# A change to a kernel

A Trainium2 kernel in Tile for eight cores. Each change is traced through the code before it is run; then its result is given, and at the end why.

## The inputs

From the reference program:

~~~python
D_MODEL = 1024
BATCH = 1
SEQ = 128
DEPTH = 2
DEC_BATCH = 1
DEC_SEQ = 1024
PAST_LEN = 128
GRID_W = 64
EPS = 1e-6
D_A = 512
SHORT_K = 3
EMB_DIM = 33
FILT_ORDER = 64
DECAY_TARGET = 1e-2
FAST_DECAY_PCT = 0.3
SLOW_DECAY_PCT = 1.5
MIN_DECAY = math.log(DECAY_TARGET) / SLOW_DECAY_PCT
MAX_DECAY = math.log(DECAY_TARGET) / FAST_DECAY_PCT
N_HEADS_B = 8
Q_RANK = 256
KV_RANK = 256
NOPE_DIM = 64
ROPE_DIM = 32
V_DIM = 64
ROPE_BASE = 10000.0
D_B = N_HEADS_B * V_DIM
QK_DIM = NOPE_DIM + ROPE_DIM
ATTN_SCALE = 1.0 / math.sqrt(QK_DIM)
Q_BLOCK = 128
D_C = 1024
N_GROUPS_C = 8
G_C = D_C // N_GROUPS_C
N_EVEN = (DEPTH + 1) // 2
N_ODD = DEPTH // 2
IN_E = 4 * D_A + Q_RANK + KV_RANK + ROPE_DIM + D_B
SPLIT_E = [3 * D_A, 4 * D_A, 4 * D_A + Q_RANK, 4 * D_A + Q_RANK + KV_RANK, 4 * D_A + Q_RANK + KV_RANK + ROPE_DIM]
kernel_name = 'hybrid_hyena_mla_fnet_prefix_step'
~~~

The reference program's inputs, by name, type and shape, before any split over the cores:

~~~text
x_prompt: bfloat16 [1, 128, 1024]
x_sample: bfloat16 [1, 1024, 1024]
c: bfloat16 [1, 1024]
cache_ckv: bfloat16 [1, 1, 128, 256]
cache_krope: bfloat16 [1, 1, 128, 32]
c_ctx: bfloat16 [1024]
norm_g: bfloat16 [2, 1024]
w_mod: bfloat16 [2, 1024, 3072]
b_mod: bfloat16 [2, 3072]
w_in_e: bfloat16 [1, 1024, 3104]
conv_w: bfloat16 [1, 3, 1536]
conv_b: bfloat16 [1, 1536]
filt_w1: bfloat16 [1, 33, 64]
filt_b1: bfloat16 [1, 64]
filt_w2: bfloat16 [1, 64, 64]
filt_b2: bfloat16 [1, 64]
filt_w3: bfloat16 [1, 64, 1024]
hyena_skip: bfloat16 [1, 512]
q_norm_g: bfloat16 [1, 256]
kv_norm_g: bfloat16 [1, 256]
w_uq: bfloat16 [1, 256, 768]
w_ukv: bfloat16 [1, 256, 1024]
w_out_e: bfloat16 [1, 1024, 1024]
w_in_o: bfloat16 [1, 1024, 2048]
fnet_w: bfloat16 [1, 8, 128, 128]
w_out_o: bfloat16 [1, 1024, 1024]
final_g: bfloat16 [1024]
~~~

## The kernel

This version passes the check below. Parts that the changes do not touch are left out, as marked.

~~~python
import math
import numpy as np
from concourse import mybir
import concourse.bass as bass
BF = mybir.dt.bfloat16
FH = mybir.dt.float16
F32 = mybir.dt.float32
ALU = mybir.AluOpType
ACT = mybir.ActivationFunctionType
AX = mybir.AxisListType
GROUPS = [list(range(8))]
EPS = 1e-6
SCALE = 1.0 / math.sqrt(96.0)
TWO_PI = 2.0 * math.pi
MESH = ("core_a", "core_b", "hbm")
def input_shard_spec():
    return {
        "x_sample": (None, MESH, None),
        "x_prompt": (None, MESH, None),
        "w_mod": (None, None, MESH),
        "b_mod": (None, MESH),
        "w_uq": (None, None, MESH),
        "w_ukv": (None, None, MESH),
        "fnet_w": (None, MESH, None, None),
    }
def perm128():
    p = np.arange(128)
    return 2 * (p % 64) + p // 64
def perm1024():
    return (128 * np.arange(8)[:, None] + perm128()[None, :]).reshape(-1)
# ... lines 31 to 48 left out
    def put(name, arr):
        arr = np.asarray(arr, dtype=np.float64)
        full = np.zeros((128, arr.shape[1]))
        full[: arr.shape[0]] = arr
        off[name] = (sum(a.shape[1] for a in cols), arr.shape[1])
        cols.append(full)
# ... lines 55 to 76 left out
    sg = np.array([-1.0, 1.0])[None, None, :, None]
# ... lines 78 to 111 left out
def kernel(tc, ins, outs):
    nc = tc.nc
    ins = {k: v[tuple(slice(None) for _ in v.shape)] for k, v in ins.items()}
    T = const_tables()
    off = T["off"]
    d_dct = nc.inline_tensor(T["dct"], name="k_dct")
    d_fseq = nc.inline_tensor(T["fseq"], name="k_fseq")
    d_blob = nc.inline_tensor(T["blob"], name="k_blob")
    d_ident = nc.inline_tensor(T["ident"], name="k_ident")
    d_rope = nc.inline_tensor(T["rope"], name="k_rope")
    d_z = nc.inline_tensor(T["z"], name="k_z")
    d_core = nc.inline_tensor(T["core"], name="k_core")
    pid_s = nc.sync.partition_id()
    with tc.tile_pool(name="sb", bufs=1) as sb, tc.tile_pool(
        name="ps", bufs=2, space=bass.MemoryType.PSUM
    ) as pp:
        def psB(shape, dt=F32, name="pB"):
            return pp.tile(shape, dt, name=name, tag="B", bufs=4)
        def psM(shape, dt=F32, name="pM"):
            return pp.tile(shape, dt, name=name, tag="M", bufs=4)
        CHAINS = (
            "woe oall", "dct opall", "xall0 woo0", "xall1 woo1", "wlat fseq0", "lall fseq1",
            "wmod0 mall1", "mall0 x_e", "wmod1 x_o", "farg0 farg1 on", "turn0 turn1 dft_k fo_p", "latTp onesf",
            "xT vx xa", "xh_s0 qT payu", "xh_p0 va payg", "hown sg gotu", "junk xg gotg", "z uA yT",
            "h1f uB wr yT1", "hd x1c sv xf", "habs thg ya thg1", "core x0c yRo", "vxT fo_s",
            "eo sq_e sq_o", "xs vxr t1_ks t1_s", "xp t2_ks t2_s", "hp0 ue", "cm_ks yRe", "cm_s sg1",
            "h2 dft_v PQ", "wz od", "lats latp dg1", "t1_kp t1_p", "t2_kp t2_p",
        )
        TAGS = {n: f"c{i}" for i, c in enumerate(CHAINS) for n in c.split()}
        def st(shape, dt, name, bufs=None):
            kw = {}
            if name in TAGS:
                kw["tag"] = TAGS[name]
            if bufs:
                kw["bufs"] = bufs
            return sb.tile(shape, dt, name=name, **kw)
        mm = nc.tensor.matmul
        V = nc.vector
        S = nc.scalar
        P = nc.gpsimd
        def after(one, anchor, sync=True):
            tc.add_manual_dep(
                one.ins, anchor.ins.name,
                mybir.DependencyInfo(
                    mybir.DependencyClass.Sync if sync else mybir.DependencyClass.NoSync,
                    mybir.DependencyReason.DATA,
                ),
                reason="order",
            )
            return one
        with tc.manual_schedule():
            wz = st([128, 512], FH, "wz")
            V.memset(wz[:], 0.0)
            dmy = st([128, 1], F32, "dmy")
            V.memset(dmy[:], 0.0)
            vecs = st([16, 128], BF, "vecs")
            vecn = st([24, 128], BF, "vecn")
            ident_t = st([128, 128], FH, "ident")
            xs = st([128, 1024], BF, "xs")
            xp = st([16, 1024], BF, "xp")
            wmod0 = st([128, 8, 384], BF, "wmod0")
            wmod1 = st([128, 8, 384], BF, "wmod1")
            bmod = st([2, 2, 384], BF, "bmod")
            z = st([33, 1152], FH, "z")
            fw1 = st([33, 64], BF, "fw1")
            fw2 = st([64, 64], BF, "fw2")
            fb = st([64, 2], BF, "fb")
            wm = st([128, 8, 320], BF, "wm")
            SY = nc.sync.dma_start
            wmv = ins["w_mod"].rearrange("l (k p) n -> l p k n", p=128)
            win = ins["w_in_e"][0].rearrange("(k p) n -> p k n", p=128)
            def load_wm(i):
                c0 = (512, 0, 1024, 1536, 2592)[i]
                SY(out=wm[:, :, 64 * i : 64 * i + 64], in_=win[:, :, bass.ds(pid_s * 64 + c0, 64)])
            P.dma_start(out=ident_t[:], in_=d_ident[:, :])
            P.dma_start(out=vecs[8:16, :], in_=ins["c_ctx"].rearrange("(k p) -> k p", p=128))
            P.dma_start(out=z[:], in_=d_z[:, :])
            P.dma_start(out=fw1[:], in_=ins["filt_w1"][0])
            P.dma_start(out=fb[:, 0:1], in_=ins["filt_b1"][0].unsqueeze(1))
            P.dma_start(out=fb[:, 1:2], in_=ins["filt_b2"][0].unsqueeze(1))
            P.dma_start(out=fw2[:], in_=ins["filt_w2"][0])
            ident = ident_t[:]
            for par in range(2):
                SY(
                    out=xs[64 * par : 64 * par + 64, :],
                    in_=ins["x_sample"][0].rearrange("(j t) d -> t j d", t=2)[par],
                )
            S.activation(dmy[:], dmy[:], ACT.Tanh)
            nc.scalar.dma_start(out=vecs[0:8, :], in_=ins["c"][0].rearrange("(k p) -> k p", p=128))
            nc.scalar.dma_start(out=xp[:], in_=ins["x_prompt"][0])
            for h in range(2):
                SY(out=wmod0[:, 4 * h : 4 * h + 4], in_=wmv[0][:, 4 * h : 4 * h + 4])
            SY(out=bmod[:], in_=ins["b_mod"].partition_broadcast(2))
            for i in range(3):
                load_wm(i)
            SY(out=vecn[0:16, :], in_=ins["norm_g"].rearrange("l (k p) -> (l k) p", p=128))
            SY(out=vecn[16:24, :], in_=ins["final_g"].rearrange("(k p) -> k p", p=128))
# ... lines 209 to 220 left out
            SIN_S = TWO_PI * (1.0 - 1e-6)
            junk = st([128, 1024], BF, "junk")
            def rstd_from(ss, parts, n, tag):
                r = st([128, n], F32, f"rs_{tag}")
                e = st([128, n], F32, f"re_{tag}")
                P.tensor_tensor(out=e[0:parts], in0=ss, in1=epst[0:parts, 0:1].broadcast_to((parts, n)), op=ALU.add)
                P.tensor_tensor(out=r[0:parts], in0=e[0:parts], in1=mhalf[0:parts, 0:n], op=ALU.pow)
                return r
            def mean_sq(dst, parts, src, n):
                S.activation(junk[0:parts, 0:n], src, ACT.Square, scale=1.0 / math.sqrt(n), accum_out=dst)
            def exchange(pairs, stream):
                with tc.collective(
                    replica_groups=GROUPS, shared_outs=[d for d, *_ in pairs], sems=len(pairs), stream=stream
                ) as cc:
                    incs = [
                        cc.remote_dma_broadcast_einops(d, s_, remote_sem=cc.sems[i], **{how: pat})
                        for i, (d, s_, how, pat) in enumerate(pairs)
                    ]
                    for i, (d, *_) in enumerate(pairs):
                        cc.wait_inc(cc.sems[i], incs[i], acquire=[d])
            def warm(n, cols=512, src=None):
                pw = psM([128, 512])
                for i in range(n):
                    mm(pw[:, 0:cols], lhsT=wz[:, 0:128], rhs=wz[:, 0:cols] if src is None else src, start=True, stop=True)
            ALLG = "R p f -> S p R f"
# ... lines 246 to 294 left out
            def filt_turn(layer, arg):
                turn = st([64, 1152], F32, f"turn{layer}")
                V.tensor_scalar(
                    out=turn[:], in0=arg[:, 0:1152], scalar1=12582912.0, scalar2=12582912.0, op0=ALU.add, op1=ALU.subtract
                )
                V.tensor_tensor(out=arg[:, 0:1152], in0=arg[:, 0:1152], in1=turn[:], op=ALU.subtract)
# ... lines 301 to 304 left out
            def mod_row(l, wmod):
                pm_ = psB([2, 384])
                for k in range(8):
                    mm(pm_[:], lhsT=silc[:, k], rhs=wmod[:, k], start=(k == 0), stop=(k == 7))
                mrow = st([2, 384], FH, f"mrow{l}")
                V.tensor_tensor(out=mrow[:], in0=pm_[:], in1=bmod[:, l], op=ALU.add)
                return mrow
# ... lines 312 to 341 left out
            def mcols(l, mall):
                pc = psB([128, 24, 2])
                for j in range(24):
                    mm(
                        pc[:, j], lhsT=mall[:, j // 3, (j % 3) * 128 : (j % 3) * 128 + 128], rhs=ident[0:2, 0:2],
                        start=True, stop=True,
                    )
                return pc
            def mcols2(l, pc):
                a = st([128, 2, 8], F32, f"ada_a{l}")
                sg_ = st([128, 2, 2, 8], F32, f"ada_s{l}")
                for c in range(2):
                    V.scalar_tensor_tensor(
                        out=a[:, c], in0=pc[:, 8:16, c], scalar=1.0, in1=vT[:, 8 * l : 8 * l + 8],
                        op0=ALU.add, op1=ALU.mult,
                    )
                    a_m = V.tensor_copy(sg_[:, 0, c], pc[:, 0:8, c])
                for c in range(2):
                    V.tensor_copy(sg_[:, 1, c], pc[:, 16:24, c])
                return a, sg_[:, 0], sg_[:, 1], a_m
            pc0 = mcols(0, mall0)
            warm(6)
# ... lines 364 to 367 left out
            for k in range(8):
                if k % 2 == 0:
                    V.tensor_scalar(
                        out=hown[:, k], in0=xT[:, k, 0:128], scalar1=a0[:, 0, k : k + 1], scalar2=s0[:, 0, k : k + 1],
                        op0=ALU.mult, op1=ALU.add,
                    )
            V.tensor_copy(xTr[:, :, 0:128], ptr[:])
# ... lines 375 to 381 left out
            cb = ins["conv_b"][0].rearrange("(g c) -> g c", g=3)
            ch = bass.ds(pid_s * 64, 64)
            after(SY(out=wlat[:, 0:4], in_=win[:, 0:4, 2048:2592]), a_m)
            SY(out=wlat[:, 4:8], in_=win[:, 4:8, 2048:2592])
            SY(out=core[:], in_=d_core[bass.ds(pid_s, 1)].rearrange("o p f -> (o p) f"))
            SY(out=fw3[:], in_=ins["filt_w3"][0].rearrange("k (d c) -> k d c", d=2)[:, :, bass.ds(pid_s * 64, 64)])
            SY(out=qg[:], in_=ins["q_norm_g"][0].partition_broadcast(128))
            SY(out=vb[0:3, 0:64], in_=cw[:, 1, ch])
# ... lines 390 to 393 left out
            SY(out=vb[7:8, 0:64], in_=cb[2:3, ch])
            SY(out=vb[8:9, 0:64], in_=cb[0:1, ch])
            SY(out=vb[9:10, 0:64], in_=ins["hyena_skip"][0:1, ch])
            dct = st([128, 8, 1024], FH, "dct")
            def load_dct(q):
                SY(out=dct[:, 2 * q : 2 * q + 2].rearrange("p b c -> p (b c)"), in_=d_dct[:, 2048 * q : 2048 * q + 2048])
            load_dct(0)
            wuq0 = st([128, 2, 128], BF, "wuq0")
            SY(out=wuq0[:, :, 0:96], in_=ins["w_uq"][0].rearrange("(k p) n -> p k n", p=128))
            wukv = st([128, 2, 128], BF, "wukv")
            SY(out=wukv[:], in_=ins["w_ukv"][0].rearrange("(k p) n -> p k n", p=128))
            load_dct(1)
            cckv = st([128, 256], BF, "cckv")
            SY(out=cckv[:], in_=ins["cache_ckv"][0, 0])
            SY(out=ckr[:, 64:96], in_=ins["cache_krope"][0, 0])
            load_dct(2)
            rope = st([128, 1024], FH, "rope")
            SY(out=rope[:], in_=d_rope[:, :])
            blob = st([128, T["blob"].shape[1]], FH, "blob")
            load_dct(3)
            SY(out=blob[:], in_=d_blob[:, :])
            for i in (3, 4):
                load_wm(i)
            def cst(name):
                o, n = off[name]
                return blob[:, o : o + n]
            def filt_sin():
                for d in range(2):
                    S.activation(
                        h2[:, d, 0:1024].rearrange("p (b t j) -> p b t j", b=8, t=2),
                        arg[:, d : d + 1024].rearrange("p (b j t) -> p b t j", b=8, t=2),
                        ACT.Sin, scale=SIN_S,
                    )
                    S.activation(h2[:, d, 1024:1152], arg[:, 1024 + d : 1152 + d], ACT.Sin, scale=SIN_S)
            hp0 = st([128, 8, 128], FH, "hp0")
            def filt_turn1():
                V.tensor_scalar(
                    out=turn1[:], in0=arg[:, 0:1152], scalar1=12582912.0, scalar2=12582912.0, op0=ALU.add, op1=ALU.subtract
                )
            turn1 = st([64, 1152], F32, "turn1")
            for k in range(8):
                xk = xall[k // 4][:, :, k % 4]
                src_s = xk[:, :, 0:128]
                src_p = xk[:, :, 128:144]
# ... lines 438 to 442 left out
                else:
                    V.tensor_scalar(
                        out=src_s, in0=src_s, scalar1=a0[:, 0, k : k + 1], scalar2=s0[:, 0, k : k + 1],
                        op0=ALU.mult, op1=ALU.add,
                    )
                P.tensor_scalar(
                    out=dst_p, in0=src_p, scalar1=a0[:, 1, k : k + 1], scalar2=s0[:, 1, k : k + 1],
                    op0=ALU.mult, op1=ALU.add,
                )
            for k in range(1, 8, 2):
# ... lines 453 to 459 left out
            P.memset(kT[96:97, :], 1.0)
            def proj_mm(c0, m, h, ps=None):
                n = 512 if h < 2 else 128
                pS = (ps or psB)([128, 512])
                for k in range(8):
                    rhs = xall[k // 4][:, 4 * h : 4 * h + 4, k % 4, 0:128] if h < 2 else hp0[:, k]
                    mm(pS[0:m, 0:n], lhsT=wm[:, k, c0 : c0 + m], rhs=rhs, start=(k == 0), stop=(k == 7))
                    if k == 3 and h < 2:
                        yield pS
                yield pS
            def run(g):
                r = None
                for r in g:
                    pass
                return r
            uA = st([128, 1156], FH, "uA")
            uB = st([64, 1156], FH, "uB")
# ... lines 477 to 480 left out
            def evac_u(u, m, ps_, h):
                if h < 2:
                    return S.copy(
                        u[0:m, 1 + 512 * h : 513 + 512 * h].rearrange("p (s j t) -> p s t j", s=4, t=2),
                        ps_[0:m].rearrange("p (s t j) -> p s t j", s=4, t=2),
                    )
                return S.copy(u[0:m, 1027:1155], ps_[0:m, 0:128])
            def lat_mm(hsrc):
                pl = psB([128, 512])
                pr_ = psB([128, 32])
                for k in range(8):
                    mm(pl[:], lhsT=hsrc(k), rhs=wlat[:, k, 0:512], start=(k == 0), stop=(k == 7))
                    mm(pr_[:], lhsT=hsrc(k), rhs=wlat[:, k, 512:544], start=(k == 0), stop=(k == 7))
                return pl, pr_
            def lat_norm(pl, tag):
                ss = st([128, 2], F32, f"ss_{tag}")
                for i in range(2):
                    mean_sq(ss[:, i : i + 1], 128, pl[:, 256 * i : 256 * i + 256], 256)
                r = rstd_from(ss[:], 128, 2, f"l{tag}")
                lat = st([128, 640], FH, f"lat{tag}")
                V.memset(lat[:, 512:640], 0.0)
                return r, lat
            def lat_scale(pl, r, lat):
                for i, g in enumerate((qg, kvg)):
                    V.scalar_tensor_tensor(
                        out=lat[:, 256 * i : 256 * i + 256], in0=pl[:, 256 * i : 256 * i + 256], scalar=r[:, i : i + 1],
                        in1=g[:], op0=ALU.mult, op1=ALU.mult,
                    )
            def lat_T(lat):
                pt = psB([128, 5, 128], FH)
                for i in range(5):
                    nc.tensor.transpose(pt[:, i], lat[:, 128 * i : 128 * i + 128], ident)
                return pt
# ... lines 514 to 564 left out
            for h in (1, 2):
                ps_ = run(proj_mm(128, 64, h, psM))
                evac_u(uB, 64, ps_, h)
            pj = psB([128, 8, 64])
# ... lines 569 to 582 left out
            def conv(u, m, d0, h):
                pS = (psB if u is uA else psM)([128, 512])
                n = 512 if h < 2 else 128
                for t in range(3):
                    if h < 2:
                        rhs = u[0:m, 512 * h + t : 512 * h + t + 512].rearrange("p (s j t) -> p s t j", s=4, t=2)
                    else:
                        rhs = u[0:m, 1026 + t : 1154 + t]
                    mm(pS[0:m, 0:n], lhsT=diag[0:m, d0 + t, 0:m], rhs=rhs, start=(t == 0), stop=(t == 2))
                return pS
            x1c = st([64, 1152], FH, "x1c")
            x0c = st([64, 1152], FH, "x0c")
            vx = st([64, 1152], FH, "vx")
            for h in range(3):
                t0, n = 512 * h, 512 if h < 2 else 128
                ps_ = conv(uA, 128, 0, h)
                S.activation(x1c[:, t0 : t0 + n], ps_[0:64, 0:n], ACT.Identity, bias=vbT[0:64, 6:7])
                S.activation(x0c[:, t0 : t0 + n], ps_[64:128, 0:n], ACT.Identity, bias=vbT[0:64, 8:9])
                ps_ = conv(uB, 64, 3, h)
                V.scalar_tensor_tensor(
                    out=vx[:, t0 : t0 + n], in0=ps_[0:64, 0:n], scalar=vbT[0:64, 7:8], in1=x1c[:, t0 : t0 + n],
                    op0=ALU.add, op1=ALU.mult,
                )
            plp, krp = lat_mm(lambda k: hp0[:, k])
            r_p, lat_p = lat_norm(plp, "p")
            S.activation(dmy[:], dmy[:], ACT.Exp)
            sv = st([64, 1152], FH, "sv")
            P.tensor_scalar(out=sv[:], in0=vx[:], scalar1=vbT[0:64, 9:10], scalar2=None, op0=ALU.mult)
            vxr = st([64, 1024], FH, "vxr")
            V.tensor_copy(vxr[:], vx[:, 0:1024][:, ::-1])
            vxT = st([128, 9, 2, 64], FH, "vxT")
            def vx_T():
                pvt = psB([128, 8, 2, 64], FH)
                for b in range(8):
                    nc.tensor.transpose(pvt[:, b, 0], vx[:, 128 * b : 128 * b + 128], ident[0:64, 0:64])
                for b in range(8):
                    nc.tensor.transpose(pvt[:, b, 1], vxr[:, 128 * b : 128 * b + 128], ident[0:64, 0:64])
                pvtp = psB([128, 64], FH)
                nc.tensor.transpose(pvtp[:], vx[:, 1024:1152], ident[0:64, 0:64])
                S.copy(vxT[:, 0:8], pvt[:])
                for d in range(2):
                    S.copy(vxT[:, 8, d], pvtp[:])
            latTp = st([128, 5, 128], FH, "latTp")
            stk = st([128, 32], BF, "stk")
            stc = st([128, 256], BF, "stc")
            def lat_p_scale():
                V.tensor_copy(lat_p[:, 512 + 64 : 512 + 96], krp[:])
                V.tensor_copy(stk[:], krp[:])
                lat_scale(plp, r_p, lat_p)
                V.scalar_tensor_tensor(
                    out=stc[:], in0=plp[:, 256:512], scalar=r_p[:, 1:2], in1=kvg[:], op0=ALU.mult, op1=ALU.mult
                )
            h0 = st([64, 4], F32, "h0")
            def norms():
                for i, (b0, b1, c0) in enumerate(((0, 8, 0), (8, 9, 1024))):
                    pn = psB([64, 2])
                    nb = (b1 - b0) * 2
                    q = 0
                    for b in range(b0, b1):
                        for d in range(2):
                            mm(pn[:, 0:1], lhsT=habs[:, b, d], rhs=ones[:], start=(q == 0), stop=(q == nb - 1))
                            q += 1
                            if q == 8:
                                yield
                    mm(pn[:, 1:2], lhsT=fw3[:, 1], rhs=h2c[:, i : i + 1], start=True, stop=True)
                    S.activation(h0[:, 2 * i : 2 * i + 1], pn[:, 1:2], ACT.Abs)
                    V.tensor_tensor(out=h0[:, 2 * i + 1 : 2 * i + 2], in0=pn[:, 0:1], in1=h0[:, 2 * i : 2 * i + 1], op=ALU.add)
                    yield
                V.reciprocal(rn[:], h0[:].rearrange("p (i c) -> p i c", c=2)[:, :, 1])
                V.tensor_scalar(out=rn[:, 0:1], in0=rn[:, 0:1], scalar1=1.0 / 32.0, scalar2=None, op0=ALU.mult)
                V.tensor_scalar(out=rn[:, 1:2], in0=rn[:, 1:2], scalar1=32.0 / 128.0, scalar2=None, op0=ALU.mult)
            def dft(src, o):
                for h in range(2):
                    po = psB([128, 4, 128])
                    for f in range(4 * h, 4 * h + 4):
                        for s_ in range(8):
                            mm(
                                po[:, f - 4 * h], lhsT=dct[:, s_, 128 * f : 128 * f + 128], rhs=src(s_),
                                start=(s_ == 0), stop=(s_ == 7),
                            )
                        if f % 4 < 3:
                            yield
                    S.copy(o[:, 4 * h : 4 * h + 4].rearrange("p f d c -> p f (d c)"), po[:])
                    yield
            def dft_p(src, o):
                po = psB([128, 2, 64])
                mm(po[:, 0], lhsT=cst("c128"), rhs=src[:, 0], start=True, stop=True)
                mm(po[:, 1], lhsT=cst("s128"), rhs=src[:, 1], start=True, stop=True)
                S.copy(o[:, 0], po[:])
            def cmul(eng, o, k0, k1, nb, tag, sign):
                t1 = st([128, nb, 2, 64], FH, f"t1_{tag}")
                t2 = st([128, nb, 2, 64], FH, f"t2_{tag}")
                r = st([128, nb, 2, 64], FH, f"cm_{tag}")
                for d in range(2):
                    eng.tensor_tensor(out=t1[:, :, d], in0=o[:, :, d], in1=k0, op=ALU.mult)
                    eng.tensor_tensor(out=t2[:, :, d], in0=o[:, :, 1 - d], in1=k1, op=ALU.mult)
                    eng.tensor_tensor(
                        out=r[:, :, d], in0=t1[:, :, d], in1=t2[:, :, d],
                        op=ALU.add if (sign > 0) == (d == 0) else ALU.subtract,
                    )
                return r
            bc = lambda nm, nb: cst(nm).unsqueeze(2).broadcast_to((128, nb, 64))
            dk = st([128, 8, 2, 64], FH, "dft_k")
            dkp = st([128, 1, 2, 64], FH, "dftp_k")
            dv = st([128, 8, 2, 64], FH, "dft_v")
            dvp = st([128, 1, 2, 64], FH, "dftp_v")
            g_dk = dft(lambda s_: eo[:, s_].rearrange("p d c -> p (d c)"), dk)
            g_dv = dft(lambda s_: vxT[:, s_].rearrange("p d c -> p (d c)"), dv)
            V.tensor_copy(kT[64:96, 0:128], ccT[64:96, 2])
            qT = st([128, 1152], FH, "qT")
            for h in range(2):
                c = slice(512 * h, 512 * h + 512)
                pq = psB([128, 512])
                for i in range(2):
                    mm(pq[:], lhsT=wuq0[:, i], rhs=lall[:, 4 * h : 4 * h + 4, i], start=(i == 0), stop=(i == 1))
                V.tensor_tensor(out=qT[:, c], in0=pq[:], in1=rope[:, c], op=ALU.mult)
                V.tensor_tensor(out=qT[64:96, c], in0=qT[64:96, c], in1=qT[96:128, c], op=ALU.add)
                pk = psB([128, 512])
                for i in range(2):
                    mm(pk[0:64], lhsT=wukv[:, i, 0:64], rhs=lall[:, 4 * h : 4 * h + 4, 2 + i], start=(i == 0), stop=(i == 1))
                S.copy(kT[0:64, 128 + 512 * h : 640 + 512 * h], pk[0:64])
                V.tensor_copy(
                    kT[64:96, 128 + 512 * h : 640 + 512 * h].rearrange("p (r t) -> p r t", r=4), lall[64:96, 4 * h : 4 * h + 4, 4]
                )
            pk2 = psB([128, 128])
            for i in range(2):
                mm(pk2[0:64], lhsT=wukv[:, i, 0:64], rhs=ccT[:, i], start=(i == 0), stop=(i == 1))
            S.copy(kT[0:64, 0:128], pk2[0:64])
            def prompt_qk():
                lat_p_scale()
                plt = lat_T(lat_p)
                V.tensor_copy(latTp[:], plt[:])
                V.tensor_copy(kT[64:96, 1152:1280], latTp[64:96, 4])
                pk2 = psB([128, 2, 128])
                for i in range(2):
                    mm(pk2[0:64, 0], lhsT=wukv[:, i, 0:64], rhs=latTp[:, 2 + i], start=(i == 0), stop=(i == 1))
                for i in range(2):
                    mm(pk2[0:96, 1], lhsT=wuq0[:, i, 0:96], rhs=latTp[:, i], start=(i == 0), stop=(i == 1))
                S.copy(kT[0:64, 1152:1280], pk2[0:64, 0])
                S.mul(qT[0:96, 1024:1152], pk2[0:96, 1], SCALE)
                SY(out=outs[2][0, 0], in_=stc[:])
                SY(out=outs[3][0, 0], in_=stk[:])
            va = st([128, 10, 65], FH, "va")
            P.memset(va[:, :, 64:65], 2.0)
            def values():
                for t0 in (0, 5):
                    pvv = psB([128, 5, 64])
                    for t in range(t0, t0 + 5):
                        for i in range(2):
                            lhs = ccT[:, i] if t == 0 else (lall[:, t - 1, 2 + i] if t < 9 else latTp[:, 2 + i])
                            mm(pvv[:, t - t0], lhsT=lhs, rhs=wukv[:, i, 64:128], start=(i == 0), stop=(i == 1))
                    S.copy(va[:, t0 : t0 + 5, 0:64], pvv[:])
                    yield
            mx = st([128, 9, 3], F32, "mx")
            V.memset(mx[:], -3.0e38)
            nm = st([128, 9], FH, "nm")
            def neg_max(g0, g1):
                m1 = st([128, 4], F32, f"m1_{g0}")
                n = g1 - g0
                V.reduce_max(m1[:, 0:n], mx[:, g0:g1], axis=AX.X)
                V.tensor_scalar(out=nm[:, g0:g1], in0=m1[:, 0:n], scalar1=-1.0, scalar2=None, op0=ALU.mult)
            def max_row(g0, g1):
                n = g1 - g0
                pmr = psB([128, 4, 128])
                for i in range(n):
                    mm(pmr[96:97, i], lhsT=nm[:, g0 + i : g0 + i + 1], rhs=ident, start=True, stop=True, tile_position=(0, 96))
                S.copy(qT[96:97, 128 * g0 : 128 * g1].rearrange("p (a b) -> p a b", b=128), pmr[96:97, 0:n])
            def maxima(g0, g1):
                if g0 == 8:
                    pS = psM([128, 512])
                    mm(pS[:, 0:128], lhsT=qT[0:96, 1024:1152], rhs=kT[0:96, 1152:1280], start=True, stop=True)
                    V.reduce_max(mx[:, 8, 0:1], pS[:, 0:128], axis=AX.X)
                    neg_max(8, 9)
                    yield
                    return
                pS2 = psM([128, 4, 128])
                for q in range(g0, g1):
                    mm(pS2[:, q - g0], lhsT=qT[0:96, 128 * q : 128 * q + 128], rhs=kT[0:96, 0:128], start=True, stop=True)
                V.reduce_max(mx[:, g0:g1, 2], pS2[:], axis=AX.X)
                yield
                for q in range(g0, g1):
                    for h in range(2):
                        pS = psM([128, 512])
                        mm(pS[:], lhsT=qT[0:96, 128 * q : 128 * q + 128], rhs=kT[0:96, 128 + 512 * h : 640 + 512 * h], start=True, stop=True)
                        V.reduce_max(mx[:, q, h : h + 1], pS[:], axis=AX.X)
                        yield
                neg_max(g0, g1)
                yield
            sg = st([128, 1152], FH, "sg")
            def gates():
                thg = st([128, 1152], FH, "thg")
                for h in range(3):
                    t0, n = 512 * h, 512 if h < 2 else 128
                    for ps_ in proj_mm(192, 128, h):
                        yield
                    c = slice(t0, t0 + n)
                    S.activation(thg[:, c], ps_[:, 0:n], ACT.Tanh, scale=0.5)
                    V.scalar_tensor_tensor(out=sg[:, c], in0=thg[:, c], scalar=1.0, in1=ps_[:, 0:n], op0=ALU.add, op1=ALU.mult)
                    yield
            yT = st([128, 8, 144], FH, "yT")
            on = st([128, 9, 128], FH, "on")
            P.memset(on[:, :, 0:64], 0.0)
            def attend(h):
                q0, qn = (512 * h, 512) if h < 2 else (1024, 128)
                kts = list(range(9)) if h < 2 else [9]
                nq = qn // 128
                po = psB([128, 4, 65], name="po")
                pend = []
                def pv_(j, kt, pe):
                    for q in range(nq):
                        mm(
                            po[:, q], lhsT=pe[:, 128 * q : 128 * q + 128], rhs=va[:, kt],
                            start=(j == 0 and q == 0), stop=(j == len(kts) - 1 and q == nq - 1),
                        )
                for j, kt in enumerate(kts):
                    pst = psM([128, 512])
                    mm(pst[:, 0:qn], lhsT=kT[:, 128 * kt : 128 * kt + 128], rhs=qT[0:97, q0 : q0 + qn], start=True, stop=True)
                    pe = st([128, 512], FH, "pexp", bufs=3)
                    S.activation(pe[:, 0:qn], pst[:, 0:qn], ACT.Exp)
                    pend.append((j, kt, pe))
                    if len(pend) > 2:
                        pv_(*pend.pop(0))
                    yield
                while pend:
                    pv_(*pend.pop(0))
                    yield
                rr_ = st([128, 4], F32, f"rr{h}")
                V.reciprocal(rr_[:, 0:nq], po[:, 0:nq, 64])
                V.tensor_tensor(
                    out=on[:, 4 * h : 4 * h + nq, 64:128], in0=po[:, 0:nq, 0:64],
                    in1=rr_[:, 0:nq].unsqueeze(2).broadcast_to((128, nq, 64)), op=ALU.mult,
                )
                yield
            def attend2(h):
                q0, qn = (512 * h, 512) if h < 2 else (1024, 128)
                nq = qn // 128
                pot = psB([128, 4, 128], FH)
                for q in range(nq):
                    nc.tensor.transpose(pot[:, q], on[:, 4 * h + q], ident)
                if h < 2:
                    V.tensor_tensor(
                        out=yT[64:128, 4 * h : 4 * h + 4, 0:128], in0=pot[64:128],
                        in1=sg[64:128, q0 : q0 + qn].rearrange("p (r t) -> p r t", r=4), op=ALU.mult,
                    )
                else:
                    V.tensor_tensor(
                        out=yT[64:128, :, 128:144], in0=pot[64:128, 0].rearrange("p (r t) -> p r t", r=8),
                        in1=sg[64:128, q0 : q0 + qn].rearrange("p (r t) -> p r t", r=8), op=ALU.mult,
                    )
            def weave(a, b, na=1, nb=1):
                done = object()
                while True:
                    for _ in range(na):
                        if next(a, done) is done:
                            return
                    for _ in range(nb):
                        next(b, None)
            def chain(*gs):
                for g in gs:
                    yield from g
            def chain_pairs(*gs):
                while True:
                    for g in gs:
                        next(g, None)
                    yield
            def step(f, *a):
                f(*a)
                yield
            def inverse(yv):
                py = []
                for h in range(2):
                    py.append(psB([128, 512]))
                    for f in range(8):
                        mm(
                            py[h][:], lhsT=yv[:, f].rearrange("p d c -> p (d c)"), rhs=dct[:, f, 512 * h : 512 * h + 512],
                            start=(f == 0), stop=(f == 7),
                        )
                        if f % 2 and f < 7:
                            yield
                    S.mul(wr[:, 512 * (1 - h) : 512 * (1 - h) + 512], py[h][64:128][:, ::-1], rn[:, 0:1])
                    yield
                for h in range(2):
                    c = slice(512 * h, 512 * h + 512)
                    V.tensor_tensor(out=wr[:, c], in0=wr[:, c], in1=sv[:, c], op=ALU.add)
                    V.scalar_tensor_tensor(
                        out=ya[:, c], in0=py[h][0:64], scalar=rn[:, 0:1], in1=wr[:, c], op0=ALU.mult, op1=ALU.add
                    )
                    V.tensor_tensor(
                        out=yT[0:64, 4 * h : 4 * h + 4, 0:128], in0=ya[:, c].rearrange("p (r t) -> p r t", r=4),
                        in1=xg[:, c].rearrange("p (r t) -> p r t", r=4), op=ALU.mult,
                    )
                    yield
            def hyena_prompt():
                yvp = cmul(V, dvp, kfp[:, :, 0], kfp[:, :, 1], 1, "p", -1)
                pyp = psB([128, 128])
                mm(pyp[0:64], lhsT=yvp[:, 0, 0], rhs=cst("c128"), start=True, stop=False)
                mm(pyp[0:64], lhsT=yvp[:, 0, 1], rhs=cst("s128"), start=False, stop=True)
                V.scalar_tensor_tensor(
                    out=ya[:, 1024:1152], in0=pyp[0:64], scalar=rn[:, 1:2], in1=sv[:, 1024:1152], op0=ALU.mult, op1=ALU.add
                )
                V.tensor_tensor(
                    out=yT[0:64, :, 128:144], in0=ya[:, 1024:1152].rearrange("p (r t) -> p r t", r=8),
                    in1=xg[:, 1024:1152].rearrange("p (r t) -> p r t", r=8), op=ALU.mult,
                )
            fill0 = chain(step(vx_T), g_dk)
            weave(maxima(0, 4), fill0)
            run(fill0)
            dft_p(eo[:, 8], dkp)
            kf = cmul(P, dk, bc("rc", 8), bc("rs", 8), 8, "ks", 1)
            kfp = cmul(P, dkp, bc("rcp", 1), bc("rsp", 1), 1, "kp", 1)
            woe = st([128, 8, 1024], BF, "woe")
            for h in range(2):
                SY(
                    out=woe[64 * h : 64 * h + 64],
                    in_=ins["w_out_e"][0, 512 * h : 512 * h + 512].rearrange("(s p) n -> p s n", p=64),
                )
            SY(out=wmod1[:], in_=wmv[1])
            wino = ins["w_in_o"][0].rearrange("(k p) n -> p k n", p=128)
            wio = []
            for i, wname in enumerate(("wu", "wg")):
                w_ = st([128, 8, 1024], BF, wname)
                for h in range(2):
                    SY(out=w_[:, 4 * h : 4 * h + 4], in_=wino[:, 4 * h : 4 * h + 4, 1024 * i : 1024 * i + 1024])
                wio.append(w_)
            fnw = st([128, 128], BF, "fnw")
            SY(out=fnw[:], in_=ins["fnet_w"][0, 0])
            fseq = [st([128, 4, 1024], FH, "fseq0")]
            SY(out=fseq[0][:].rearrange("p b c -> p (b c)"), in_=d_fseq[:, 0:4096])
            prompt_qk()
            fill = chain(g_dv, step(dft_p, vxT[:, 8], dvp), norms(), gates())
            vals = values()
            next(vals, None)
            max_row(0, 4)
            next(fill, None)
            next(vals, None)
            weave(maxima(8, 9), fill)
            next(fill, None)
            att0 = chain(attend(0), attend(2))
            weave(maxima(4, 8), chain_pairs(att0, fill))
            max_row(8, 9)
            max_row(4, 8)
            xg = st([64, 1152], FH, "xg")
            wr = st([64, 1024], FH, "wr")
            ya = st([64, 1152], FH, "ya")
            weave(fill, att0)
            run(att0)
            yv = cmul(V, dv, kf[:, :, 0], kf[:, :, 1], 8, "s", -1)
            V.tensor_tensor(out=xg[:], in0=x0c[:], in1=sg[0:64, :], op=ALU.mult)
            att1 = chain(attend(1))
            for _ in range(3):
                next(att1, None)
            mrow1 = mod_row(1, wmod1)
            attend2(0)
            attend2(2)
            weave(chain(step(hyena_prompt), inverse(yv)), att1)
            run(att1)
            attend2(1)
            mall1 = st([2, 8, 384], FH, "mall1")
            exchange([(mall1[:], mrow1[:], "repeat", ALLG)], "m")
            fseq.append(st([128, 4, 1024], FH, "fseq1"))
            SY(out=fseq[1][:].rearrange("p b c -> p (b c)"), in_=d_fseq[:, 4096:8192])
            woo = [st([128, 4, 1024], BF, f"woo{h}") for h in range(2)]
            woov = ins["w_out_o"][0].rearrange("(k p) n -> p k n", p=128)
            for h in range(2):
                SY(out=woo[h][:], in_=woov[:, 4 * h : 4 * h + 4])
            def late_small():
                pc1 = mcols(1, mall1)
                pab = psB([128, 2, 128])
                mm(pab[:, 0], lhsT=cst("gc"), rhs=fnw[:], start=True, stop=True)
                mm(pab[:, 1], lhsT=cst("gs"), rhs=fnw[:], start=True, stop=True)
                AB = st([128, 2, 128], FH, "AB")
                r = mcols2(1, pc1)
                V.tensor_copy(AB[:], pab[:])
                return r, AB
            def out_proj(y_t, w_t, gates_, res, tag, scaled, meantime):
                yR = st([128, 8, 144], FH, f"yR{tag}")
# ... lines 959 to 962 left out
                for f0 in (0, 3, 6):
# ... lines 964 to 969 left out
                    for i in range(n):
                        f = f0 + i
                        for c, sl in ((0, slice(0, 128)), (1, slice(128, 144))):
                            V.scalar_tensor_tensor(
                                out=x_[:, f, sl], in0=po[:, i, sl], scalar=gates_[:, c, f : f + 1], in1=res[:, f, sl],
                                op0=ALU.mult, op1=ALU.add,
                            )
                        scaled(x_, f)
                    S.activation(sq[:, f0 : f0 + n], x_[:, f0 : f0 + n], ACT.Square, scale=1.0 / 32.0)
                return x_, sq
            xa = st([128, 8, 146], FH, "xa")
            L1 = {}
            def between():
                (L1["a"], L1["s"], L1["g"], _), L1["AB"] = late_small()
                V.tensor_copy(xa[:, :, 144:146], L1["s"].rearrange("p c k -> p k c"))
            def scaled1(x_, f):
                for c, sl in ((0, slice(0, 128)), (1, slice(128, 144))):
                    if f % 2:
                        S.mul(xa[:, f, sl], x_[:, f, sl], L1["a"][:, c, f : f + 1])
                    else:
                        P.tensor_scalar(out=xa[:, f, sl], in0=x_[:, f, sl], scalar1=L1["a"][:, c, f : f + 1], scalar2=None, op0=ALU.mult)
# ... lines 991 to 1041 left out
            PQ = st([128, 2, 1152], FH, "PQ")
# ... lines 1043 to 1078 left out
            def scaled2(x_, f):
                if f % 2:
                    S.mul(xf[:, f], x_[:, f], vT[:, 16 + f : 17 + f])
                else:
                    P.tensor_scalar(out=xf[:, f], in0=x_[:, f], scalar1=vT[:, 16 + f : 17 + f], scalar2=None, op0=ALU.mult)
# ... lines 1084 to 1112 left out
~~~

## The check

Each version is built for the chip and then run in the instruction-level simulator with its race detector on. The run must end, and the outputs must be finite and agree with the reference within bounds. A version can fail by a data race, a semaphore race, a deadlock, NaN or inf, wrong values, a read of memory that it has not written, or a refusal by the build. The simulator fills memory that was never written with NaN and refuses most reads of bytes that still belong to an earlier tile. Tile gives a tile its slot at its first write; tiles of one tag take their slots in the order in which the code first writes them, while other ready work may be reordered; a deadlock over slots is found when the kernel is built.

## Change 1, to the kernel above

~~~diff
--- before.py
+++ after.py
@@ -182,7 +182,7 @@
             win = ins["w_in_e"][0].rearrange("(k p) n -> p k n", p=128)
             def load_wm(i):
                 c0 = (512, 0, 1024, 1536, 2592)[i]
-                SY(out=wm[:, :, 64 * i : 64 * i + 64], in_=win[:, :, bass.ds(pid_s * 64 + c0, 64)])
+                return SY(out=wm[:, :, 64 * i : 64 * i + 64], in_=win[:, :, bass.ds(pid_s * 64 + c0, 64)])
             P.dma_start(out=ident_t[:], in_=d_ident[:, :])
             P.dma_start(out=vecs[8:16, :], in_=ins["c_ctx"].rearrange("(k p) -> k p", p=128))
             P.dma_start(out=z[:], in_=d_z[:, :])
@@ -412,8 +412,6 @@
             blob = st([128, T["blob"].shape[1]], FH, "blob")
             load_dct(3)
             SY(out=blob[:], in_=d_blob[:, :])
-            for i in (3, 4):
-                load_wm(i)
             def cst(name):
                 o, n = off[name]
                 return blob[:, o : o + n]
@@ -627,8 +625,8 @@
             stc = st([128, 256], BF, "stc")
             def lat_p_scale():
                 V.tensor_copy(lat_p[:, 512 + 64 : 512 + 96], krp[:])
+                lat_scale(plp, r_p, lat_p)
                 V.tensor_copy(stk[:], krp[:])
-                lat_scale(plp, r_p, lat_p)
                 V.scalar_tensor_tensor(
                     out=stc[:], in0=plp[:, 256:512], scalar=r_p[:, 1:2], in1=kvg[:], op0=ALU.mult, op1=ALU.mult
                 )
@@ -695,7 +693,9 @@
                 pq = psB([128, 512])
                 for i in range(2):
                     mm(pq[:], lhsT=wuq0[:, i], rhs=lall[:, 4 * h : 4 * h + 4, i], start=(i == 0), stop=(i == 1))
-                V.tensor_tensor(out=qT[:, c], in0=pq[:], in1=rope[:, c], op=ALU.mult)
+                a_q = V.tensor_tensor(out=qT[:, c], in0=pq[:], in1=rope[:, c], op=ALU.mult)
+                if h == 0:
+                    a_q0 = a_q
                 V.tensor_tensor(out=qT[64:96, c], in0=qT[64:96, c], in1=qT[96:128, c], op=ALU.add)
                 pk = psB([128, 512])
                 for i in range(2):
@@ -709,10 +709,11 @@
                 mm(pk2[0:64], lhsT=wukv[:, i, 0:64], rhs=ccT[:, i], start=(i == 0), stop=(i == 1))
             S.copy(kT[0:64, 0:128], pk2[0:64])
             def prompt_qk():
-                lat_p_scale()
                 plt = lat_T(lat_p)
                 V.tensor_copy(latTp[:], plt[:])
                 V.tensor_copy(kT[64:96, 1152:1280], latTp[64:96, 4])
+                yield
+                yield
                 pk2 = psB([128, 2, 128])
                 for i in range(2):
                     mm(pk2[0:64, 0], lhsT=wukv[:, i, 0:64], rhs=latTp[:, 2 + i], start=(i == 0), stop=(i == 1))
@@ -720,8 +721,7 @@
                     mm(pk2[0:96, 1], lhsT=wuq0[:, i, 0:96], rhs=latTp[:, i], start=(i == 0), stop=(i == 1))
                 S.copy(kT[0:64, 1152:1280], pk2[0:64, 0])
                 S.mul(qT[0:96, 1024:1152], pk2[0:96, 1], SCALE)
-                SY(out=outs[2][0, 0], in_=stc[:])
-                SY(out=outs[3][0, 0], in_=stk[:])
+                yield
             va = st([128, 10, 65], FH, "va")
             P.memset(va[:, :, 64:65], 2.0)
             def values():
@@ -849,31 +849,30 @@
                 f(*a)
                 yield
             def inverse(yv):
-                py = []
                 for h in range(2):
-                    py.append(psB([128, 512]))
+                    py = psB([128, 512])
                     for f in range(8):
                         mm(
-                            py[h][:], lhsT=yv[:, f].rearrange("p d c -> p (d c)"), rhs=dct[:, f, 512 * h : 512 * h + 512],
+                            py[:], lhsT=yv[:, f].rearrange("p d c -> p (d c)"), rhs=dct[:, f, 512 * h : 512 * h + 512],
                             start=(f == 0), stop=(f == 7),
                         )
                         if f % 2 and f < 7:
                             yield
-                    S.mul(wr[:, 512 * (1 - h) : 512 * (1 - h) + 512], py[h][64:128][:, ::-1], rn[:, 0:1])
+                    S.mul(wr[:, 512 * (1 - h) : 512 * (1 - h) + 512], py[64:128][:, ::-1], rn[:, 0:1])
+                    c = slice(512 * h, 512 * h + 512)
+                    V.scalar_tensor_tensor(
+                        out=ya[:, c], in0=py[0:64], scalar=rn[:, 0:1], in1=sv[:, c], op0=ALU.mult, op1=ALU.add
+                    )
                     yield
-                for h in range(2):
+                for h in (1, 0):
                     c = slice(512 * h, 512 * h + 512)
-                    V.tensor_tensor(out=wr[:, c], in0=wr[:, c], in1=sv[:, c], op=ALU.add)
-                    V.scalar_tensor_tensor(
-                        out=ya[:, c], in0=py[h][0:64], scalar=rn[:, 0:1], in1=wr[:, c], op0=ALU.mult, op1=ALU.add
-                    )
+                    V.tensor_tensor(out=ya[:, c], in0=ya[:, c], in1=wr[:, c], op=ALU.add)
                     V.tensor_tensor(
                         out=yT[0:64, 4 * h : 4 * h + 4, 0:128], in0=ya[:, c].rearrange("p (r t) -> p r t", r=4),
                         in1=xg[:, c].rearrange("p (r t) -> p r t", r=4), op=ALU.mult,
                     )
                     yield
             def hyena_prompt():
-                yvp = cmul(V, dvp, kfp[:, :, 0], kfp[:, :, 1], 1, "p", -1)
                 pyp = psB([128, 128])
                 mm(pyp[0:64], lhsT=yvp[:, 0, 0], rhs=cst("c128"), start=True, stop=False)
                 mm(pyp[0:64], lhsT=yvp[:, 0, 1], rhs=cst("s128"), start=False, stop=True)
@@ -884,12 +883,21 @@
                     out=yT[0:64, :, 128:144], in0=ya[:, 1024:1152].rearrange("p (r t) -> p r t", r=8),
                     in1=xg[:, 1024:1152].rearrange("p (r t) -> p r t", r=8), op=ALU.mult,
                 )
-            fill0 = chain(step(vx_T), g_dk)
+            lat_p_scale()
+            pqk = prompt_qk()
+            def dk_and_prompt():
+                for i, _ in enumerate(g_dk):
+                    yield
+                    if i in (0, 2, 4):
+                        next(pqk, None)
+            fill0 = chain(step(vx_T), dk_and_prompt())
             weave(maxima(0, 4), fill0)
             run(fill0)
             dft_p(eo[:, 8], dkp)
             kf = cmul(P, dk, bc("rc", 8), bc("rs", 8), 8, "ks", 1)
             kfp = cmul(P, dkp, bc("rcp", 1), bc("rsp", 1), 1, "kp", 1)
+            after(load_wm(3), a_q0)
+            load_wm(4)
             woe = st([128, 8, 1024], BF, "woe")
             for h in range(2):
                 SY(
@@ -908,7 +916,9 @@
             SY(out=fnw[:], in_=ins["fnet_w"][0, 0])
             fseq = [st([128, 4, 1024], FH, "fseq0")]
             SY(out=fseq[0][:].rearrange("p b c -> p (b c)"), in_=d_fseq[:, 0:4096])
-            prompt_qk()
+            run(pqk)
+            SY(out=outs[2][0, 0], in_=stc[:])
+            SY(out=outs[3][0, 0], in_=stk[:])
             fill = chain(g_dv, step(dft_p, vxT[:, 8], dvp), norms(), gates())
             vals = values()
             next(vals, None)
@@ -924,17 +934,18 @@
             xg = st([64, 1152], FH, "xg")
             wr = st([64, 1024], FH, "wr")
             ya = st([64, 1152], FH, "ya")
+            yv = cmul(V, dv, kf[:, :, 0], kf[:, :, 1], 8, "s", -1)
+            yvp = cmul(V, dvp, kfp[:, :, 0], kfp[:, :, 1], 1, "p", -1)
             weave(fill, att0)
             run(att0)
-            yv = cmul(V, dv, kf[:, :, 0], kf[:, :, 1], 8, "s", -1)
-            V.tensor_tensor(out=xg[:], in0=x0c[:], in1=sg[0:64, :], op=ALU.mult)
-            att1 = chain(attend(1))
-            for _ in range(3):
+            att1 = attend(1)
+            for _ in range(2):
                 next(att1, None)
             mrow1 = mod_row(1, wmod1)
+            V.tensor_tensor(out=xg[:], in0=x0c[:], in1=sg[0:64, :], op=ALU.mult)
             attend2(0)
             attend2(2)
-            weave(chain(step(hyena_prompt), inverse(yv)), att1)
+            weave(chain(inverse(yv)), chain(att1, step(hyena_prompt)))
             run(att1)
             attend2(1)
             mall1 = st([2, 8, 384], FH, "mall1")
~~~

### Trace

1. Hunks in order.
 - `load_wm` now returns its DMA. The calls for i = 3, 4 (`wm` columns 192:320) leave the spot after the `blob` load.
 - `lat_p_scale`: `stk` copy and `lat_scale` swap (`krp`, `plp`, `lat_p`).
 - `a_q0` names the first `qT` rope multiply.
 - `prompt_qk` becomes a generator with three yields. It loses `lat_p_scale()` and the two output DMAs.
 - `inverse`: one `py` (tag B) per half, `ya` formed early, halves of `wr` added last in order 1, 0.
 - `hyena_prompt`: `yvp` moves out of it.
 - `dk_and_prompt` interleaves `pqk` into the dk transform. `load_wm(3)` and `load_wm(4)` reappear, the first behind `a_q0`.
 - The prompt outputs follow `run(pqk)`.
 - `yv`, `yvp` move ahead of `weave(fill, att0)`. `att1` gets two early steps instead of three, `xg` moves behind `mod_row`, and `hyena_prompt` goes to the second side of the last weave.

2. `load_wm`. Does any reader of `wm[:, :, 192:320]` precede the moved load? The printed reader is `proj_mm(192, 128, h)` in `gates`, which is started through `fill`, built after the load. Lines 514 to 564 are left out. `after(load_wm(3), a_q0)` makes the sync queue wait on a vector instruction that is earlier in the code, and that multiply needs `rope` and `wuq0`, whose sync loads precede it. No cycle forms there, and `load_wm` returns the object that `after` needs for `.ins`.

3. `lat_p_scale`. The two swapped statements write different bytes: `stk`, and `lat_p[:, 0:512]`. The call at kernel level comes after `qg`, `kvg`, `r_p`, `plp` and `krp` exist, and before `lat_T(lat_p)`. Calling it earlier releases two B slots sooner.

4. `pqk` by hand. `g_dk` yields 8 times (4 per half). `dk_and_prompt` advances `pqk` after i = 0 (transposes, `latTp`, `kT[64:96, 1152:1280]`), after i = 2 (only passes to the second yield), and after i = 4 (`pk2`, `kT[0:64, 1152:1280]`, `qT[0:96, 1024:1152]`).
 `run(fill0)` exhausts `g_dk`, so all three occur. Their readers, `maxima(8, 9)`, `attend(2)` and `values` tile 9, come later. B tiles live at once are the transform's `po` plus `plt` or `pk2`, below four. The outputs `stc` and `stk` were written in step 3.

5. `yv` and `yvp` moved up. Is `dv` complete when the vector engine is given `cmul(V, dv, ...)`? Steps of `fill` before that point: one `next`, one in `weave(maxima(8, 9), fill)` (that generator yields once), one `next`, then `weave(maxima(4, 8), chain_pairs(att0, fill))`.
 `maxima(4, 8)` yields 1 + 8 + 1 = 10 times, so `fill` has advanced 13 steps. `g_dv` takes 8, `dft_p(vxT[:, 8], dvp)` is step 9, `norms` takes 10 to 12, and step 13 finishes `norms` and enters `gates`. So both `dv` and `dvp` are written. `kf` and `kfp` come from GpSimd earlier, and the semaphores for those reads are Tile's.
 Slots: `t1_s` follows `t1_ks` and `vxr`; `t2_s` follows `t2_ks`; `t1_p` follows `t1_kp`. All last readers are already issued, so no slot cycle.

6. `inverse` arithmetic. Old: ya = py·rn + (wr + sv). New: ya = py·rn + sv, then + wr. The h = 0 trip writes `wr[512:1024]` and `ya[0:512]`; the h = 1 trip writes `wr[0:512]` and `ya[512:1024]`. The last loop reads both only after both trips.
 `ya` shares a slot with `habs` and `thg`; `weave(fill, att0)` runs `fill` to its end, so the last `thg` read precedes the first `ya` write. Each vector op has at most one PSUM input. The sum is unchanged up to fp16 rounding.

7. `xg` after `mod_row`: `sg` is complete once `fill` is exhausted, and `xg` is first read in `inverse` or `hyena_prompt`, later. `mrow1` needs `wmod1`, loaded before.

8. The last weave. Does `hyena_prompt` still run? The line is `weave(chain(inverse(yv)), chain(att1, step(hyena_prompt)))`. `weave` returns as soon as its first side is done, so the second side gets exactly as many `next` calls as the first side yields.
 First side: in `inverse`, `if f % 2 and f < 7: yield` gives f = 1, 3, 5, thus 3, plus one after the `ya` write, 4 per half, 8 for both; the loop `for h in (1, 0)` adds 2. Total 10.
 Second side: `attend(1)` has `kts` of 9, so 9 yields. `pend` holds 2 at the loop's end, giving 2 more, and one follows the normalisation. Total 12. `for _ in range(2)` consumed 2, leaving 10.

9. Trips. Call 1 to the second side gives yield 3 of `att1`, call 5 gives yield 7, call 10 gives yield 12, the one after the write to `on`. The eleventh `next` of `inverse` returns `done`, and `weave` returns at once. Only an eleventh call to the second side would end `att1` and enter `step(hyena_prompt)`. The chain object is anonymous and is dropped.
 Could `run(att1)` reach it? `att1` is now the bare generator `attend(1)`, so `run` only exhausts that. The next line is `attend2(1)`. No other printed line calls `hyena_prompt`.
 With three early steps the tenth call would have reached it; with two it falls one short. In the old form `step(hyena_prompt)` stood on the first side, which `weave` always exhausts.

10. What is missing then. `hyena_prompt` is the printed writer of `yT[0:64, :, 128:144]` and `ya[:, 1024:1152]`. `attend2(2)` writes only partitions 64:128 of those `yT` columns, and `inverse` only columns 0:128. Partitions 0:64 of the 16 prompt columns in each of 8 blocks receive nothing.
 `yT` shares one slot with `z` and `uA`: `uA` occupies 2312 bytes per partition and `yT` 8·144·2 = 2304, so the holes lie over bytes last held by `uA`.

11. Is that region read? The body of `out_proj` is partly left out, including the use of `y_t`. The printed part allocates `yR` as [128, 8, 144] and applies `(1, slice(128, 144))` to the projection, so the prompt columns of `yT` are carried to the output rows. The send of `yT` is the first access to the hole.

12. Weighing. The slots, sync waits and moved products hold on the printed lines. The lost call is fixed at trace time by generator counts, so it happens on every schedule. The forecast is that the kernel is stopped when the output projection first takes `yT[0:64, :, 128:144]`, bytes that this tile never wrote and that belonged to `uA`. Were such a read allowed, NaN or wrong prompt outputs would follow, but the refused read comes first.

Verdict before the run: it reads memory that it has not written, or goes out of bounds (chance of passing: 4 in 100).

### Result

The version read memory that it had not written, or went out of bounds.

~~~text
concourse.bass_interp.WorkerFailure: Worker process crashed during simulation: 1 (exit code 1), 2 (exit code 1), 3 (exit code 1), 4 (exit code 1), 5 (exit code 1), 6 (exit code 1), 7 (exit code 1), 8 (exit code 1)
Worker 1 raised RuntimeError: Attempt to read data for sbuf tensor yT_704 (id: 114) accessed memory that's potentially conflicting with
- uA_418 (line 147, id: 73)
(The other workers' errors are in this exception's `raised`, and on stderr.)
~~~

## Trying a fix

Steps 8 to 10 found it: ten `next` calls stop before `step(hyena_prompt)`. The message's read of `yT_704` (id 114) meets bytes of `uA_418` (line 147, id 73), the hole of step 10. The repair tried here keeps the second chain by name and exhausts it before `attend2(1)`.

~~~diff
--- before.py
+++ after.py
@@ -946,6 +946,7 @@
             attend2(0)
             attend2(2)
-            weave(chain(inverse(yv)), chain(att1, step(hyena_prompt)))
-            run(att1)
+            att1_tail = chain(att1, step(hyena_prompt))
+            weave(chain(inverse(yv)), att1_tail)
+            run(att1_tail)
             attend2(1)
             mall1 = st([2, 8, 384], FH, "mall1")
~~~

`run(att1_tail)` ends the suspended `att1` and then enters `hyena_prompt` once, whatever the yield counts, so partitions 0:64 of the prompt columns are written before `yT` is sent. `pyp` takes a B slot whose earlier readers are already issued, and `yvp`, `xg`, `sv` and `rn` exist by then. What remains is a fault hidden by the early stop, such as the moved `wm` load or early `latTp` against the left-out lines. Chance of passing: 90 in 100.

The patched version passed the check.

The run confirms that exhausting `att1_tail` cures the fault; the patched version was not run on a chip. It keeps every move of the change and the repair adds no wait by hand, but `hyena_prompt` follows all of `inverse` in program order, without interleaving. Nothing printed needs another mend: `vals` also rests on a bare count, but its two `next` calls match its two yields. The pass tests the other hunks together, so none is proven alone.

## Why change 1 failed

The rule that decides is the checker's refusal of a read of bytes that still belong to an earlier tile. It bites here because the tag chain `"z uA yT"` gives both tiles one slot, and a tile owns only what it writes. Before the change, the step stood on the side of `weave` that ends the loop, so no yield count could drop it. By the printed code, a chip would be harmed too: no printed instruction computes the Hyena half of the prompt columns, so stale bytes would take its place (not run; the use of `y_t` in `out_proj` is left out).

The trace in hindsight. Steps 8 and 9 decided it, and step 10 turned the lost call into the unwritten region; all three hold.

Step 11's "The send of `yT` is the first access to the hole" rests on left-out lines; the message confirms a read of `yT` but not which instruction made it. Step 2 left open lines 514 to 564 as possible early readers of `wm[:, :, 192:320]`. The patched version keeps the moved loads, `pqk` and the early `yv`, so those doubts are settled for the simulator.

To carry over. When work is moved to the side of an interleaver that stops with the other side, keep the chain holding that work by name and exhaust it afterwards. Where nothing exhausts it, count the yields on both sides, less every step already consumed, and check that the calls reach the work.
